# A change to a kernel

A Trainium2 kernel in Tile for eight cores. Each change is traced through the code before it is run; then its result is given, and at the end why.

## The inputs

From the reference program:

~~~python
D_MODEL = 1024
BATCH = 1
SEQ = 512
DEPTH = 2
GRID_W = 64
CTX_LEN = 256
EPS = 1e-6
CONV_DIM = 512
CONV_K = 31
MLSTM_HEADS = 4
MLSTM_DIM = 1024
MLSTM_HEAD_DIM = MLSTM_DIM // MLSTM_HEADS
MLSTM_CHUNK = 64
M_INIT = -1e30
ATTN_HEADS = 8
ATTN_KV_HEADS = 2
ATTN_GROUP = ATTN_HEADS // ATTN_KV_HEADS
ATTN_HEAD_DIM = 64
ATTN_DIM = ATTN_HEADS * ATTN_HEAD_DIM
KV_DIM = ATTN_KV_HEADS * ATTN_HEAD_DIM
Q_BLOCK = 128
ROPE_THETA = 10000.0
D_FF = 2816
FFN_CONV_K = 3
N_BRANCH = 3
IN_SIZES = (2 * CONV_DIM, 3 * MLSTM_DIM, MLSTM_DIM, 4 * MLSTM_HEADS, ATTN_DIM, KV_DIM, KV_DIM, N_BRANCH * D_MODEL)
N_IN = sum(IN_SIZES)
kernel_name = "hybrid_conv_mlstm_gqa_prefix_dit_block"
_drawn_inputs = setup_float32
def setup_float32(seed: int = 0) -> dict:
    key = jax.random.key(0)
    ks = jax.random.split(key, 32)
    f32 = jnp.float32
    D = D_MODEL
    L = DEPTH
    def nrm(i, shape, scale):
        return jax.random.normal(ks[i], shape, f32) * scale
    fb = jnp.linspace(3.0, 6.0, MLSTM_HEADS, dtype=f32)
    zh = jnp.zeros((MLSTM_HEADS,), f32)
    gate_base = jnp.concatenate([zh, fb, zh, fb])
    return {
        "x": nrm(0, (BATCH, SEQ, D), 1.0),
        "c": nrm(1, (BATCH, D), 1.0),
        "ctx": nrm(2, (BATCH, CTX_LEN, D), 1.0),
        "c_ctx": nrm(3, (D,), 1.0),
        "ada_w": nrm(4, (L, D, 6 * D), 0.5 * D ** -0.5),
        "ada_b": nrm(5, (L, 6 * D), 0.02),
        "norm1_w": 1.0 + nrm(6, (L, D), 0.02),
        "norm2_w": 1.0 + nrm(7, (L, D), 0.02),
        "w_in": nrm(8, (L, D, N_IN), D ** -0.5),
        "branch_gate_b": nrm(9, (L, N_BRANCH * D), 0.02),
        "conv_dw_w": nrm(10, (L, CONV_K, CONV_DIM), CONV_K ** -0.5),
        "conv_dw_b": nrm(11, (L, CONV_DIM), 0.02),
        "conv_ln_w": 1.0 + nrm(12, (L, CONV_DIM), 0.02),
        "conv_ln_b": nrm(13, (L, CONV_DIM), 0.02),
        "w_conv_out": nrm(14, (L, CONV_DIM, D), CONV_DIM ** -0.5),
        "mlstm_gate_b": gate_base + nrm(15, (L, 4 * MLSTM_HEADS), 0.1),
        "mlstm_norm_w": 1.0 + nrm(16, (L, MLSTM_DIM), 0.02),
        "w_mlstm_out": nrm(17, (L, MLSTM_DIM, D), MLSTM_DIM ** -0.5),
        "q_norm_w": 1.0 + nrm(18, (L, ATTN_HEAD_DIM), 0.02),
        "k_norm_w": 1.0 + nrm(19, (L, ATTN_HEAD_DIM), 0.02),
        "w_attn_out": nrm(20, (L, ATTN_DIM, D), ATTN_DIM ** -0.5),
        "w_out": nrm(21, (L, D, D), D ** -0.5),
        "ffn_w_up": nrm(22, (L, D, 2 * D_FF), D ** -0.5),
        "ffn_conv_w": nrm(23, (L, FFN_CONV_K, 2 * D_FF), FFN_CONV_K ** -0.5),
        "ffn_conv_b": nrm(24, (L, 2 * D_FF), 0.02),
        "ffn_w_down": nrm(25, (L, D_FF, D), D_FF ** -0.5),
    }
def setup_float32(seed=0):
    import zlib
    import numpy as np
    out = dict(_drawn_inputs(seed))
    spreads = {}
    factors = {'norm1_w': 7.08,
     'norm2_w': 6.32,
     'branch_gate_b': 8.0,
     'conv_dw_b': 8.0,
     'conv_ln_w': 8.0,
     'conv_ln_b': 8.0,
     'mlstm_norm_w': 8.0,
     'q_norm_w': 8.0,
     'k_norm_w': 8.0,
     'ffn_conv_b': 6.809}
    for name, (base, spread) in spreads.items():
        noise = np.random.default_rng([zlib.crc32(name.encode()), seed]).standard_normal(out[name].shape)
        drawn = base * np.exp(spread * noise) if base else spread * noise
        out[name] = jnp.asarray(drawn.astype(out[name].dtype))
    for name, factor in factors.items():
        out[name] = (out[name] * factor).astype(out[name].dtype)
    return out
def setup_inputs():
    return {k: jnp.asarray(v).astype(jnp.bfloat16) for k, v in setup_float32(0).items()}
~~~

## The kernel

This version passes the check below.

~~~python
import numpy as np
import ml_dtypes
import concourse.bass as bass
from concourse import mybir
BF = mybir.dt.bfloat16
H = mybir.dt.float16
F32 = mybir.dt.float32
ACTF = mybir.ActivationFunctionType
ALU = mybir.AluOpType
AXX = mybir.AxisListType.X
RG = [list(range(8))]
ALL8 = ("core_a", "core_b", "hbm")
EPS = 1e-6
P = 128
BIG = 1e30
A_N1, A_N2, A_ADAB, A_C, A_CC = 0, 8, 16, 22, 30
NA = 38
R_BGB, R_LNW, R_LNB, R_CDB, R_QK, R_FW, R_FB, R_DW, R_MN = 0, 3, 7, 11, 12, 13, 31, 37, 68
NB = 69
C_Q, C_K, C_V, C_AV, C_G, C_AQ, C_AK, C_CA, C_CG, C_MO, C_BG = (
    0, 256, 512, 640, 704, 720, 784, 848, 912, 976, 1104)
NWI = 1488
def input_shard_spec():
    return {
        "x": (None, ALL8, None),
        "ctx": (None, ALL8, None),
        "ada_w": (None, None, ALL8),
        "ada_b": (None, ALL8),
        "conv_dw_w": (None, None, ALL8),
        "conv_dw_b": (None, ALL8),
    }
def _constants():
    i = np.arange(P)
    ident = np.eye(P, dtype=np.float32)
    tri_f = (i[:, None] <= i[None, :]).astype(np.float32)
    tri_b = (i[:, None] >= i[None, :]).astype(np.float32)
    msk_f = np.where(tri_f > 0, 0.0, BIG).astype(np.float32)
    msk_b = np.where(tri_b > 0, 0.0, BIG).astype(np.float32)
    row = np.repeat(np.arange(8, dtype=np.float32), 64)
    col = np.tile(np.arange(64, dtype=np.float32), 8)
    inv = (10000.0 ** (-np.arange(16, dtype=np.float32) / 16)).astype(np.float32)
    ang = np.concatenate([row[:, None] * inv, col[:, None] * inv], axis=-1)
    cos = np.tile(np.cos(ang).T, (4, 1)).astype(np.float32)
    sin = np.tile(np.sin(ang).T, (4, 1)).astype(np.float32)
    f32 = np.concatenate([ident, tri_f, tri_b, msk_f, msk_b], axis=1)
    cs16 = np.concatenate([cos, sin], axis=1).astype(np.float16)
    bf = ml_dtypes.bfloat16
    eye2 = (i[:, None] % 64 == np.arange(64)[None, :]).astype(np.float32)
    rot = np.zeros((P, P), np.float32)
    for m in range(P):
        b, j = m // 64 * 64, m % 64
        if j < 32:
            rot[b + j + 32, m] = -1.0
        else:
            rot[b + j - 32, m] = 1.0
    bones = (i[:, None] // 64 == i[None, :] // 64).astype(np.float32)
    ones = np.ones((P, P), np.float32)
    b16 = np.concatenate([ident, eye2, rot, bones, ones], axis=1).astype(bf)
    sel = np.zeros((8, P, 4), np.float32)
    for c in range(8):
        sel[c, :, c // 2] = 1.0
    return f32, b16, sel, cs16
def kernel(tc, ins, outs):
    nc = tc.nc
    V, S, G, T, SP = nc.vector, nc.scalar, nc.gpsimd, nc.tensor, nc.sync
    pid = SP.partition_id()
    f32c, b16c, selc, cs16c = _constants()
    d_f32 = nc.inline_tensor(f32c, name="cst_f32")
    d_b16 = nc.inline_tensor(b16c, name="cst_b16")
    d_sel = nc.inline_tensor(selc.reshape(8 * P, 4), name="cst_sel")
    d_cs = nc.inline_tensor(cs16c, name="cst_cs")
    import contextlib
    es = contextlib.ExitStack()
    with es:
        es.enter_context(nc.allow_low_precision(reason="16-bit stages feeding 16-bit matmuls"))
        cp = es.enter_context(tc.sbuf_pool(name="const", bufs=1))
        wp = es.enter_context(tc.sbuf_pool(name="weights", bufs=1))
        ap_ = es.enter_context(tc.sbuf_pool(name="acts", bufs=1))
        rp = es.enter_context(tc.sbuf_pool(name="rot", bufs=2))
        psA = es.enter_context(tc.psum_pool(name="psA", bufs=4))
        psB = es.enter_context(tc.psum_pool(name="psB", bufs=4))
        def pa(name="pa"):
            return psA.tile([P, 512], F32, name=name, tag="A")
        def pb(name="pb"):
            return psB.tile([P, 512], F32, name=name, tag="B")
        def bcast(ap, axis, n):
            a = ap.unsqueeze(axis)
            shp = list(a.shape)
            shp[axis] = n
            return a.broadcast_to(shp)
        def v8(ap, n):
            return ap.rearrange("p (r t) -> p r t", t=n)
        def set_log():
            S.preload_act_table_set("natural_log_exp_and_others")
        def set_silu():
            S.preload_act_table_set("silu_and_others")
        def after(first, then):
            tc.add_manual_dep(first.ins, then.ins.name,
                              mybir.DependencyInfo(mybir.DependencyClass.Sync, mybir.DependencyReason.DATA),
                              reason="keep weight loads out of the exchange")
        wa, va, vb, wi, wg16, wca, wml, wo, wu, wd = {}, {}, {}, {}, {}, {}, {}, {}, {}, {}
        def load_ada(l):
            wa[l] = wp.tile([P, 8, 768], BF, name=f"wa{l}", tag=f"X{l}")
            SP.dma_start(out=wa[l][:], in_=ins["ada_w"][l].rearrange("(k p) n -> p k n", p=P))
        def load_va(l, q):
            t = cp.tile([NA, P], BF, name=f"va{l}")
            va[l] = t
            for r, n, src in ([(A_C, 8, ins["c"][0]), (A_CC, 8, ins["c_ctx"])] if l == 0 else []) + [
                    (A_ADAB, 6, ins["ada_b"][l]), (A_N1, 8, ins["norm1_w"][l]), (A_N2, 8, ins["norm2_w"][l])]:
                q.dma_start(out=t[r:r + n, :], in_=src.rearrange("(r n) -> r n", n=P))
        def load_vb(l):
            t = vb[l]
            def ld(r, n, src, w=P):
                SP.dma_start(out=t[r:r + n, 0:w], in_=src)
            ld(R_CDB, 1, ins["conv_dw_b"][l:l + 1, :], 64)
            ld(R_DW, 31, ins["conv_dw_w"][l], 64)
            ld(R_BGB, 3, ins["branch_gate_b"][l].rearrange("(r n) -> r n", r=3)[:, bass.ds(pid * P, P)])
            ld(R_MN, 1, ins["mlstm_norm_w"][l:l + 1, bass.ds(pid * P, P)])
            SP.dma_start(out=t[R_QK:R_QK + 1, 0:64], in_=ins["q_norm_w"][l:l + 1, :])
            SP.dma_start(out=t[R_QK:R_QK + 1, 64:128], in_=ins["k_norm_w"][l:l + 1, :])
            ld(R_LNW, 4, ins["conv_ln_w"][l].rearrange("(r n) -> r n", n=P))
            ld(R_LNB, 4, ins["conv_ln_b"][l].rearrange("(r n) -> r n", n=P))
            for h in range(2):
                for b in range(3):
                    w = P if b < 2 else 96
                    o = h * 2816 + b * P
                    ld(R_FW + (h * 3 + b) * 3, 3, ins["ffn_conv_w"][l][:, bass.ds(pid * 352 + o, w)], w)
                o = h * 2816
                ld(R_FB + h * 3, 2, ins["ffn_conv_b"][l][bass.ds(pid * 352 + o, 256)].rearrange("(r n) -> r n", n=P))
                ld(R_FB + h * 3 + 2, 1, ins["ffn_conv_b"][l:l + 1, bass.ds(pid * 352 + o + 256, 96)], 96)
        def load_win(l):
            t = wp.tile([P, 8, NWI], BF, name=f"wi{l}", tag="wi")
            wi[l] = t
            w = ins["w_in"][l]
            def ld(c0, n, off):
                SP.dma_start(out=t[:, :, c0:c0 + n],
                             in_=w[:, bass.ds(off, n)].rearrange("(k p) n -> p k n", p=P))
            h = pid // 2
            kv = pid // 4
            ld(C_CA, 64, pid * 64)
            ld(C_CG, 64, pid * 64 + 512)
            ld(C_MO, 128, pid * 128 + 4096)
            for i in range(3):
                ld(C_BG + 128 * i, 128, pid * 128 + (5904 + 1024 * i))
            g = wp.tile([P, 8, 16], BF, name=f"wg{l}", tag="wg")
            wg16[l] = g
            SP.dma_start(out=g[:], in_=w[:, 5120:5136].rearrange("(k p) n -> p k n", p=P))
            ld(C_V, 128, pid * 128 + 3072)
            ld(C_AV, 64, kv * 64 + 5776)
            ld(C_AQ, 64, pid * 64 + 5136)
            ld(C_AK, 64, kv * 64 + 5648)
            ld(C_Q, 256, h * 256 + 1024)
            ld(C_K, 256, h * 256 + 2048)
        def load_wca(l):
            wca[l] = wp.tile([P, 8, 1024], BF, name=f"wca{l}", tag="X0")
            d = SP.dma_start(out=wca[l][:, 0:4], in_=ins["w_attn_out"][l].rearrange("(k p) n -> p k n", p=P))
            SP.dma_start(out=wca[l][:, 4:8], in_=ins["w_conv_out"][l].rearrange("(k p) n -> p k n", p=P))
            return d
        def load_wml(l):
            wml[l] = wp.tile([P, 8, 1024], BF, name=f"wml{l}", tag="X1")
            return SP.dma_start(out=wml[l][:], in_=ins["w_mlstm_out"][l].rearrange("(k p) n -> p k n", p=P))
        def load_wo(l):
            wo[l] = wp.tile([P, 8, 1024], BF, name=f"wo{l}", tag="X2")
            return SP.dma_start(out=wo[l][:], in_=ins["w_out"][l].rearrange("(k p) n -> p k n", p=P))
        def load_ffn(l):
            wu[l] = wp.tile([P, 8, 704], BF, name=f"wu{l}", tag="wu")
            for h in range(2):
                d = SP.dma_start(out=wu[l][:, :, 352 * h:352 * h + 352],
                                 in_=ins["ffn_w_up"][l][:, bass.ds(pid * 352 + 2816 * h, 352)].rearrange("(k p) n -> p k n", p=P))
            wd[l] = wp.tile([P, 3, 1024], BF, name=f"wd{l}", tag="wd")
            SP.dma_start(out=wd[l][:, 0:2, :],
                         in_=ins["ffn_w_down"][l][bass.ds(pid * 352, 256), :].rearrange("(k p) n -> p k n", p=P))
            SP.dma_start(out=wd[l][0:96, 2, :], in_=ins["ffn_w_down"][l][bass.ds(pid * 352 + 256, 96), :])
            return d
        cb = cp.tile([P, 576], BF, name="cb")
        cf = cp.tile([P, 640], F32, name="cf")
        cs16 = cp.tile([P, 1024], H, name="cs16")
        xn = ap_.tile([96, 1024], BF, name="xn", tag="rs")
        sel = cp.tile([P, 4], F32, name="sel")
        gb16 = cp.tile([P, 2, 16], BF, name="gb16")
        for l in range(2):
            vb[l] = cp.tile([P, P], BF, name=f"vb{l}")
            V.memset(vb[l][:], 0.0)
        SP.dma_start(out=cb[:], in_=d_b16[:, :])
        load_va(0, S)
        SP.dma_start(out=xn[0:32], in_=ins["ctx"][0])
        SP.dma_start(out=xn[32:96], in_=ins["x"][0])
        load_ada(0)
        SP.dma_start(out=sel[:], in_=d_sel[bass.ds(pid * P, P), :])
        gbf = ins["mlstm_gate_b"].rearrange("l n -> (l n)").unsqueeze(0).broadcast_to([P, 32])
        SP.dma_start(out=gb16[:].rearrange("p l n -> p (l n)"), in_=gbf)
        load_win(0)
        load_vb(0)
        SP.dma_start(out=cf[:], in_=d_f32[:, :])
        SP.dma_start(out=cs16[:], in_=d_cs[:, :])
        load_ada(1)
        load_va(1, SP)
        load_wo(0)
        load_ffn(0)
        load_vb(1)
        ident, eye2, rot, bones, ones = (cb[:, 0:128], cb[:, 128:192], cb[:, 192:320], cb[:, 320:448], cb[:, 448:576])
        identf, tri, msk = cf[:, 0:128], (cf[:, 128:256], cf[:, 256:384]), (cf[:, 384:512], cf[:, 512:640])
        cosT, sinT = cs16[:, 0:512], cs16[:, 512:1024]
        eps = cp.tile([P, 1], F32, name="eps")
        V.memset(eps[:], EPS)
        onesf = cp.tile([P, P], F32, name="onesf")
        V.memset(onesf[:], 1.0)
        zero6 = cp.tile([P, 6], F32, name="zero6")
        V.memset(zero6[:], 0.0)
        st = cp.tile([P, 6, 64], F32, name="st")
        G.memset(st[:], 0.0)
        mr = cp.tile([64, 768], F32, name="mr")
        G.memset(mr[:], 0.0)
        NU = 15 + 256 + 15 + 512 + 16
        ub = cp.tile([P, NU], H, name="ub")
        G.memset(ub[:], 0.0)
        avt = cp.tile([P, 6, P], H, name="avt")
        G.memset(avt[:], 1.0)
        vv = cp.tile([P, 6, 130], H, name="vv")
        G.memset(vv[:], 1.0)
        kta = cp.tile([P, 768], H, name="kta")
        G.memset(kta[:], 1.0)
        qta = cp.tile([P, 768], H, name="qta")
        warm = cp.tile([P, 6], F32, name="warm")
        G.partition_broadcast(warm[:], zero6[0:1, :])
        xt = cp.tile([P, 8, 96], F32, name="xt")
        pst = psA.tile([P, 8, 96], BF, name="pst", tag="A")
        for k in range(8):
            T.transpose(pst[:, k, :], xn[0:96, k * P:(k + 1) * P], ident[0:96, 0:96])
        V.tensor_copy(xt[:], pst[:])
        vta, vt, wdg, mods, A1, A2, gbs = {}, {}, {}, {}, {}, {}, {}
        def rsqrt_act(out, in_, scale):
            S.activation(out, in_, ACTF.Ln, bias=eps[0:in_.shape[0], :], scale=scale)
            S.activation(out, out, ACTF.Exp, scale=-0.5)
        def prep_va(l):
            n = NA if l == 0 else A_C
            ps = psA.tile([P, P], BF, name="psva", tag="A")
            T.transpose(ps[:, 0:n], va[l][0:n, :], ident[0:n, 0:n])
            vta[l] = cp.tile([P, NA], F32, name=f"vta{l}")
            V.tensor_copy(vta[l][:, 0:n], ps[:, 0:n])
        def prep_vb(l):
            ps = psA.tile([P, P], BF, name="psvb", tag="A")
            T.transpose(ps[:], vb[l][:], ident)
            t = cp.tile([P, P], F32, name=f"vt{l}")
            vt[l] = t
            V.tensor_copy(t[:], ps[:])
            V.tensor_scalar(t[0:64, R_QK:R_QK + 1], t[0:64, R_QK:R_QK + 1], 0.125, None, ALU.mult)
            V.tensor_scalar(t[:, R_BGB:R_BGB + 3], t[:, R_BGB:R_BGB + 3], 0.5, None, ALU.mult)
            V.tensor_scalar(t[:, R_MN:R_MN + 1], t[:, R_MN:R_MN + 1], 0.5, None, ALU.mult)
            w2 = cp.tile([P, 16], F32, name=f"w2{l}")
            V.memset(w2[:], 0.0)
            V.tensor_scalar(w2[0:64, 0:16], t[0:64, R_DW:R_DW + 31:2], 0.5, None, ALU.mult)
            V.tensor_scalar(w2[64:128, 0:15], t[0:64, R_DW + 1:R_DW + 31:2], 0.5, None, ALU.mult)
            wdg[l] = cp.tile([P, 16, 64], BF, name=f"wdg{l}", tag="wdg")
            V.tensor_tensor(wdg[l][:], bcast(eye2, 1, 16), bcast(w2[:], 2, 64), ALU.mult)
        def prep_gates(l):
            tmp = rp.tile([P, 8, 4, 4], F32, name="gtmp", tag="w512", bufs=2)
            V.tensor_tensor(tmp[:].rearrange("p k a h -> p (k a) h"),
                            wg16[l][:].rearrange("p k (a h) -> p (k a) h", h=4),
                            bcast(sel[:], 1, 32), ALU.mult)
            V.tensor_reduce(wi[l][:, :, C_G:C_G + 4], tmp[:], AXX, ALU.add)
            tmp2 = rp.tile([P, 4, 4], F32, name="gtmp2")
            V.tensor_tensor(tmp2[:], gb16[:, l].rearrange("p (a h) -> p a h", h=4), bcast(sel[:], 1, 4), ALU.mult)
            gbs[l] = cp.tile([P, 4], F32, name=f"gbs{l}")
            V.tensor_reduce(gbs[l][:], tmp2[:], AXX, ALU.add)
        def exchange(out, in_, stream=None, **kw):
            with tc.collective(replica_groups=RG, shared_outs=[out], sems=1, stream=stream) as cc:
                (recv,) = cc.sems
                inc = cc.remote_dma_broadcast_einops(out, in_, remote_sem=recv, **kw)
                cc.wait_inc(recv, inc, acquire=[out])
        silu = cp.tile([P, 8, 4], H, name="silu")
        def prep_silu():
            cT = vta[0][:, A_C:A_C + 16].rearrange("p (v k) -> p k v", v=2)
            ce = cp.tile([P, 8, 2], F32, name="ce")
            V.tensor_scalar(ce[:], cT, -80.0, None, ALU.max)
            S.activation(ce[:], ce[:], ACTF.Exp, scale=-1.0)
            V.tensor_scalar(ce[:], ce[:], 1.0, None, ALU.add)
            V.reciprocal(ce[:], ce[:])
            V.tensor_tensor(ce[:], cT, ce[:], ALU.mult)
            V.tensor_copy(silu[:, :, 0:2], ce[:])
            V.tensor_tensor(silu[:, :, 2:4], ce[:], silu[:, :, 0:2], ALU.subtract)
        def ada(l):
            ps = pa("psada")
            for i in range(6):
                for k in range(8):
                    T.matmul(ps[:, 4 * i:4 * i + 4], wa[l][:, k, i * P:(i + 1) * P], silu[:, k, :],
                             start=(k == 0), stop=(k == 7))
            ms = cp.tile([P, 6, 2], F32, name=f"ms{l}")
            p3 = ps[:, 0:24].rearrange("p (i v) -> p i v", v=4)
            V.tensor_tensor(ms[:], p3[:, :, 2:4], bcast(vta[l][:, A_ADAB:A_ADAB + 6], 2, 2), ALU.add)
            V.tensor_tensor(ms[:], ms[:], p3[:, :, 0:2], ALU.add)
            gm = cp.tile([P, 8, 12], F32, name=f"gm{l}")
            exchange(gm[:], ms[:].rearrange("p i v -> p (i v)"), stream="m", repeat="R p f -> S p R f")
            m = gm[:].rearrange("p r w -> p (r w)").rearrange("p (c k v) -> p c k v", c=6, k=8)
            mods[l] = m
            for D, c, r in ((A1, 1, A_N1), (A2, 4, A_N2)):
                D[l] = cp.tile([P, 8, 2], F32, name=f"A{c}{l}")
                V.scalar_tensor_tensor(D[l][:], m[:, c], 1.0, bcast(vta[l][:, r:r + 8], 2, 2), ALU.add, ALU.mult)
        def norm_gather(l, which, t0):
            Tn = 96 - t0
            g = ap_.tile([P, 8, 8, Tn], H, name=f"G{which}{l}", tag="g")
            sq = rp.tile([P, 8, 96], BF, name="sq", tag="b96", bufs=3)
            ps = pa("psn")
            for hf in range(2):
                hs = slice(4 * hf, 4 * hf + 4)
                S.activation(sq[:, hs, 0:Tn], xt[:, hs, t0:96], ACTF.Square)
                for k in range(4 * hf, 4 * hf + 4):
                    T.matmul(ps[:, 0:Tn], ones, sq[:, k, 0:Tn], start=(k == 0), stop=(k == 7))
            r = rp.tile([P, 96], F32, name="rn")
            rsqrt_act(r[:, 0:Tn], ps[:, 0:Tn], 1.0 / 1024)
            hs_ = rp.tile([P, 8, Tn], H, name=f"hs{Tn}", tag="b96", bufs=3)
            V.tensor_tensor(hs_[:], xt[:, :, t0:96], bcast(r[:, 0:Tn], 1, 8), ALU.mult)
            exchange(g[:], hs_[:], repeat="R p k t -> S p R k t")
            return g
        def affine(l, which, g, A, shc, t0):
            Tn = 96 - t0
            m = mods[l]
            gl = []
            for k in range(8):
                t = ap_.tile([P, 768], H, name=f"gl{which}{l}{k}", tag=f"gl{k}")
                last = V.tensor_scalar(v8(t[:, 256:768], 64), g[:, :, k, 32 - t0:Tn], A[:, k, 0:1], m[:, shc, k, 0:1],
                                       ALU.mult, ALU.add)
                gl.append(t)
            if t0 == 0:
                for k in range(8):
                    last = V.tensor_scalar(v8(gl[k][:, 0:256], 32), g[:, :, k, 0:32], A[:, k, 1:2], m[:, shc, k, 1:2],
                                           ALU.mult, ALU.add)
            return gl, last
        set_log()
        g_first = norm_gather(0, 1, 0)
        prep_va(0)
        prep_silu()
        ada(0)
        load_wca(0)
        def layer(l, g):
            want = l == 0
            t0 = 0 if want else 32
            Tn = 96 - t0
            xs, cs_ = slice(32 - t0, Tn), slice(0, 32 - t0)
            W = wi[l]
            set_silu()
            gl, aff = affine(l, 1, g, A1[l], 0, 0)
            if not want:
                after(aff, load_ffn(1))
                load_wo(1)
            prep_vb(l)
            def proj(c0, n, do_c=True, pool=pa):
                px = pool("px")
                for k in range(8):
                    T.matmul(px[0:n, :], W[:, k, c0:c0 + n], gl[k][:, 256:768], start=(k == 0), stop=(k == 7))
                pc = None
                if do_c:
                    pc = pool("pc")
                    for k in range(8):
                        T.matmul(pc[0:n, 0:256], W[:, k, c0:c0 + n], gl[k][:, 0:256], start=(k == 0), stop=(k == 7))
                return px, pc
            snd = ap_.tile([P, 8, 6, Tn], H, name=f"snd{l}", tag="g")
            rx = ap_.tile([P, 8, 6, Tn], H, name=f"rx{l}", tag="q23")
            px, pc = proj(C_CA, 128, want)
            segs = [(px, 286, 512, xs, 64)]
            if want:
                segs.append((pc, 15, 256, cs_, 32))
            for ps, o, n, *_ in segs:
                e = rp.tile([P, 512], H, name="ce_", tag="b512", bufs=6)
                S.activation(e[0:64, 0:n], ps[64:128, 0:n], ACTF.Tanh, scale=0.5)
                V.scalar_tensor_tensor(ub[0:64, o:o + n], e[0:64, 0:n], 1.0, ps[0:64, 0:n], ALU.add, ALU.mult)
                V.tensor_copy(ub[64:128, o - 1:o - 1 + n], ub[0:64, o:o + n])
            for i in range(4):
                px, pc = proj(C_MO + 128 * i, 128, want)
                bias = 0.0 if i == 0 else vt[l][:, R_BGB + i - 1:R_BGB + i]
                S.activation(snd[:, :, 2 + i, xs], v8(px[:], 64), ACTF.Tanh, scale=0.5, bias=bias)
                if want:
                    S.activation(snd[:, :, 2 + i, cs_], v8(pc[:, 0:256], 32), ACTF.Tanh, scale=0.5, bias=bias)
                w = vt[l][:, R_MN:R_MN + 1] if i == 0 else 0.5
                V.tensor_scalar(snd[:, :, 2 + i, :], snd[:, :, 2 + i, :], w, w, ALU.mult, ALU.add)
            exchange(rx[:, :, 2:6, :], snd[:, :, 2:6, :], stream="c", rearrange="R p S b t -> S p R b t")
            prep_gates(l)
            gt = ap_.tile([P, 6, 4], F32, name=f"gt{l}", tag="gt")
            for pr in range(3):
                ps = pb("psvg")
                for j in range(2):
                    b = pr * 2 + j
                    for k in range(8):
                        T.matmul(ps[:, 196 * j:196 * j + 196], gl[k][:, b * P:(b + 1) * P], W[:, k, C_V:C_V + 196], start=(k == 0), stop=(k == 7))
                p3 = ps[:, 0:392].rearrange("p (j c) -> p j c", j=2)
                V.tensor_tensor(gt[:, 2 * pr:2 * pr + 2, :], p3[:, :, 192:196], bcast(gbs[l][:], 1, 2), ALU.add)
                S.copy(vv[:, 2 * pr:2 * pr + 2, 0:128], p3[:, :, 0:128])
                V.tensor_copy(avt[:, 2 * pr:2 * pr + 2, 64:128], p3[:, :, 128:192])
            set_log()
            fpre = gt[:, :, 1:4:2]
            lf = ap_.tile([P, 2, 6], F32, name=f"lf{l}", tag="lf")
            lfv = lf[:].rearrange("p d b -> p b d")
            t1 = ap_.tile([P, 6, 2], F32, name=f"t1{l}", tag="t1")
            S.activation(t1[:], fpre, ACTF.Abs)
            S.activation(t1[:], t1[:], ACTF.Exp, scale=-1.0)
            S.activation(t1[:], t1[:], ACTF.Ln, bias=1.0)
            V.scalar_tensor_tensor(lfv, fpre, 0.0, t1[:], ALU.min, ALU.subtract)
            aqk = proj(C_AQ, 128, True, pb)
            asq = []
            for ps, n in zip(aqk, (512, 256)):
                sq = rp.tile([P, 512], BF, name="asq", tag="b512", bufs=6)
                S.activation(sq[:, 0:n], ps[:, 0:n], ACTF.Square)
                asq.append(sq)
            psc = pb("psc")
            for d in range(2):
                T.matmul(psc[:, 6 * d:6 * d + 6], tri[d], lf[:, d, :], start=True, stop=True)
            T.matmul(psc[:, 12:24], onesf[:], lf[:].rearrange("p d b -> p (d b)"), start=True, stop=True)
            tot = ap_.tile([P, 2, 6], F32, name=f"tot{l}", tag="tot")
            V.tensor_copy(tot[:].rearrange("p d b -> p (d b)"), psc[:, 12:24])
            ex = ap_.tile([P, 2, 6], F32, name=f"ex{l}", tag="ex")
            V.tensor_tensor_scan(ex[:, 0, :], tot[:, 0, :], zero6[:], 0.0, ALU.add, ALU.add)
            V.tensor_tensor_scan(ex[:, 1, 1::-1], tot[:, 1, 1::-1], zero6[:, 0:2], 0.0, ALU.add, ALU.add)
            V.tensor_tensor_scan(ex[:, 1, 5:1:-1], tot[:, 1, 5:1:-1], zero6[:, 0:4], ex[:, 1, 0:1], ALU.add, ALU.add)
            V.tensor_tensor(ex[:], ex[:], tot[:], ALU.subtract)
            fc = ap_.tile([P, 2, 6], F32, name=f"fc{l}", tag="fc")
            V.tensor_tensor(fc[:], psc[:, 0:12].rearrange("p (d b) -> p d b", d=2), ex[:], ALU.add)
            aa = ap_.tile([P, 2, 6], F32, name=f"aa{l}", tag="aa")
            V.tensor_tensor(aa[:], gt[:, :, 0:4:2].rearrange("p b d -> p d b"), fc[:], ALU.subtract)
            V.tensor_copy(st[:, :, 0:64:32], aa[:].rearrange("p d b -> p b d"))
            ar = []
            for sq, n in zip(asq, (512, 256)):
                p2 = pb("p2") if n == 512 else pa("p2")
                T.matmul(p2[:, 0:n], bones, sq[:, 0:n], start=True, stop=True)
                r = rp.tile([P, 512], F32, name="ar", tag="w512", bufs=2)
                rsqrt_act(r[:, 0:n], p2[:, 0:n], 1.0 / 64)
                ar.append(r)
            ay = []
            for ps, r, n in zip(aqk, ar, (512, 256)):
                y = rp.tile([P, 512], H, name="ay", tag="b512", bufs=6)
                V.scalar_tensor_tensor(y[:, 0:n], ps[:, 0:n], vt[l][:, R_QK:R_QK + 1], r[:, 0:n], ALU.mult, ALU.mult)
                ay.append(y)
            qt = ap_.tile([P, 2, 768], H, name=f"qt{l}", tag="qt")
            kt = ap_.tile([P, 2, 768], H, name=f"kt{l}", tag="kt")
            def project_q(j):
                px, pc = proj(C_Q + 128 * j, 128, want)
                S.copy(qt[:, j, 256:768], px[:])
                if want:
                    S.copy(qt[:, j, 0:256], pc[:, 0:256])
            def project_k(j):
                px, pc = proj(C_K + 128 * j, 128)
                V.tensor_scalar(kt[:, j, 256:768], px[:], 1.0 / 16, None, ALU.mult)
                S.mul(kt[:, j, 0:256], pc[:, 0:256], 1.0 / 16)
            project_q(0)
            rs = ap_.tile([64, 768], F32, name=f"rs{l}", tag="rs")
            for b0, nb in ((0, 2), (2, 4)):
                ps = pb("psr")
                for j in range(nb):
                    T.transpose(ps[0:64, j * P:(j + 1) * P], st[:, b0 + j, :], identf)
                V.tensor_copy(rs[0:33, b0 * P:(b0 + nb) * P], ps[0:33, 0:nb * P])
            V.tensor_tensor_scan(mr[0:1, :], rs[0:1, :], rs[0:1, :], -1e30, ALU.max, ALU.max)
            V.tensor_tensor_scan(mr[32:33, 255::-1], rs[32:33, 255::-1], rs[32:33, 255::-1], -1e30, ALU.max, ALU.max)
            V.tensor_tensor_scan(mr[32:33, 767:255:-1], rs[32:33, 767:255:-1], rs[32:33, 767:255:-1], mr[32:33, 0:1],
                                 ALU.max, ALU.max)
            mb = []
            for d in range(2):
                t = ap_.tile([P, 768], F32, name=f"mb{d}{l}", tag=f"mb{d}")
                G.partition_broadcast(t[:], mr[32 * d:32 * d + 1, :])
                mb.append(t)
            y = ay[0]
            p3 = pb("p3")
            T.matmul(p3[:], rot, y[:], start=True, stop=True)
            a = rp.tile([P, 512], H, name="ac", tag="b512", bufs=6)
            V.tensor_tensor(a[:], y[:], cosT, ALU.mult)
            b = rp.tile([P, 512], F32, name="as", tag="w512", bufs=2)
            V.tensor_tensor(b[:], p3[:], sinT, ALU.mult)
            V.tensor_tensor(qta[0:64, 256:768], a[0:64], b[0:64], ALU.add)
            V.tensor_tensor(kta[0:64, 256:768], a[64:128], b[64:128], ALU.add)
            V.tensor_copy(qta[0:64, 0:256], ay[1][0:64, 0:256])
            V.tensor_copy(kta[0:64, 0:256], ay[1][64:128, 0:256])
            project_q(1)
            project_k(0)
            psm = pb("psmt")
            for b in range(6):
                T.transpose(psm[:, 64 * b:64 * b + 64], mr[:, b * P:(b + 1) * P], identf[0:64, 0:64])
            emc = ap_.tile([P, 2, 6], F32, name=f"emc{l}", tag="emc")
            V.tensor_tensor(emc[:], psm[:, 0:384].rearrange("p (b w) -> p w b", w=64)[:, 0:64:32, :], fc[:], ALU.add)
            V.tensor_scalar(emc[:], emc[:], -80.0, None, ALU.max)
            S.activation(emc[:], emc[:], ACTF.Exp, scale=-1.0)
            project_k(1)
            if want:
                load_wml_after = None
            PT = {}
            def weights(lo, nq, tile_):
                PT[lo] = tile_
                n = nq * P
                q0 = lo // P
                for sb in range(q0 + nq):
                    i = sb - q0
                    for d in range(2):
                        bias = aa[:, d, sb:sb + 1]
                        o = tile_[:, d, sb, :]
                        if i < 0:
                            S.activation(o[:, 0:n], mb[d][:, lo:lo + n], ACTF.Exp, scale=-1.0, bias=bias)
                            continue
                        dg = rp.tile([P, P], F32, name="dg", tag="dg", bufs=4)
                        V.scalar_tensor_tensor(dg[:], mb[d][:, lo + i * P:lo + (i + 1) * P], bias, msk[d], ALU.subtract, ALU.max)
                        S.activation(o[:, i * P:(i + 1) * P], dg[:], ACTF.Exp, scale=-1.0)
                        oa, ob = ((i + 1) * P, n) if d == 0 else (0, i * P)
                        if ob > oa:
                            S.activation(o[:, oa:ob], mb[d][:, lo + oa:lo + ob], ACTF.Exp, scale=-1.0, bias=bias)
            def scores(lo, nq):
                n = nq * P
                q0 = lo // P
                for sb in range(q0 + nq):
                    p1 = pa("ms")
                    for j in range(2):
                        T.matmul(p1[:, 0:n], kt[:, j, sb * P:(sb + 1) * P], qt[:, j, lo:lo + n], start=(j == 0), stop=(j == 1))
                    i = sb - q0
                    for d in range(2):
                        a, b = (0, n) if i < 0 else ((i * P, n) if d == 0 else (0, (i + 1) * P))
                        o = PT[lo][:, d, sb, a:b]
                        V.tensor_tensor(o, p1[:, a:b], o, ALU.mult)
            def readout(lo, nq):
                q0 = lo // P
                pt_ = psB.tile([P, 512], BF, name="pht", tag="B")
                for i in range(nq):
                    tb = q0 + i
                    ps = pb("num")
                    for d in range(2):
                        if d == 0:
                            sbs = list(range(tb + 1))
                        elif lo:
                            sbs = [0, 1] + list(range(tb, 6))
                        else:
                            sbs = list(range(tb, 2))
                        for sb in sbs:
                            T.matmul(ps[:, 129 * d:129 * d + 129], PT[lo][:, d, sb, i * P:(i + 1) * P], vv[:, sb, 0:129],
                                     start=(sb == sbs[0]), stop=(sb == sbs[-1]))
                    dn = rp.tile([P, 2], F32, name="dnm", bufs=4)
                    S.activation(dn[:], ps[:, 128:258:129], ACTF.Abs)
                    V.tensor_tensor(dn[:], dn[:], emc[:, :, tb], ALU.max)
                    V.reciprocal(dn[:], dn[:])
                    h0 = rp.tile([P, P], F32, name="h0", tag="dg", bufs=4)
                    S.activation(h0[:], ps[:, 0:128], ACTF.Copy, scale=dn[:, 0:1])
                    h1 = rp.tile([P, P], BF, name="h1", bufs=2)
                    V.scalar_tensor_tensor(h1[:], ps[:, 129:257], dn[:, 1:2], h0[:], ALU.mult, ALU.add)
                    T.transpose(pt_[:, i * P:(i + 1) * P], h1[:], ident)
                tt, tn = (xs, 64) if lo else (cs_, 32)
                V.tensor_copy(snd[:, :, 1, tt].bitcast(BF), v8(pt_[:, 0:nq * P], tn))
            weights(256, 4, ap_.tile([P, 2, 6, 512], H, name=f"PTx{l}", tag="q01"))
            if want:
                weights(0, 2, ap_.tile([P, 2, 2, 256], H, name=f"PTc{l}", tag="ptc"))
            nm = ap_.tile([P, 6], F32, name=f"nm{l}", tag="nm")
            for qb in range(0 if want else 2, 6):
                p1 = pa("s1")
                T.matmul(p1[:, 0:256], qta[0:64, qb * P:(qb + 1) * P], kta[0:64, 0:256], start=True, stop=True)
                V.reduce_max(nm[:, qb:qb + 1], p1[:, 0:256], AXX)
                if qb >= 2:
                    p2 = pb("s2")
                    T.matmul(p2[:], qta[0:64, qb * P:(qb + 1) * P], kta[0:64, 256:768], start=True, stop=True)
                    t = rp.tile([P, 1], F32, name="nm2")
                    V.reduce_max(t[:], p2[:], AXX)
                    V.tensor_tensor(nm[:, qb:qb + 1], nm[:, qb:qb + 1], t[:], ALU.max)
            for _, o, n, tt, tn in segs:
                ps = pb("pcv")
                for j in range(16):
                    T.matmul(ps[0:64, 0:n], wdg[l][:, j, :], ub[:, o - 15 + 2 * j:o - 15 + 2 * j + n],
                             start=(j == 0), stop=(j == 15))
                S.activation(snd[0:64, :, 0, tt], v8(ps[0:64, 0:n], tn), ACTF.Identity, bias=vt[l][0:64, R_CDB:R_CDB + 1])
            exchange(rx[0:64, :, 0, :], snd[0:64, :, 0, :], stream="c", rearrange="R p S t -> S p R t")
            pr_ = pb("pnm")
            for j in range(4):
                T.transpose(pr_[0:1, j * P:(j + 1) * P], nm[:, 2 + j:3 + j], identf)
            V.tensor_scalar(qta[64:65, 256:768], pr_[0:1, 0:512], -1.0, None, ALU.mult)
            if want:
                pr_ = pb("pnm")
                for j in range(2):
                    T.transpose(pr_[0:1, j * P:(j + 1) * P], nm[:, j:j + 1], identf)
                V.tensor_scalar(qta[64:65, 0:256], pr_[0:1, 0:256], -1.0, None, ALU.mult)
            scores(256, 4)
            for lo, b0, nb in ((256, 2, 4), (0, 0, 2)):
                if lo == 0 and not want:
                    continue
                n = nb * P
                po = pb("po")
                kbs = 6 if lo else 2
                for kb in range(kbs):
                    p1 = pa("sT")
                    T.matmul(p1[:, 0:n], kta[0:65, kb * P:(kb + 1) * P], qta[0:65, lo:lo + n], start=True, stop=True)
                    pe = rp.tile([P, 512], H, name="pexp", tag="b512", bufs=6)
                    S.activation(pe[:, 0:n], p1[:, 0:n], ACTF.Exp)
                    T.matmul(po[:, 0:n], avt[:, kb, :], pe[:, 0:n], start=(kb == 0), stop=(kb == kbs - 1))
                dn = rp.tile([P, 512], F32, name="dn", tag="w512", bufs=2)
                S.activation(dn[64:128, 0:n], po[0:64, 0:n], ACTF.Ln)
                S.activation(dn[64:128, 0:n], dn[64:128, 0:n], ACTF.Exp, scale=-1.0)
                tt, tn = (xs, 64) if lo else (cs_, 32)
                V.tensor_tensor(snd[64:128, :, 0, tt], v8(po[64:128, 0:n], tn), v8(dn[64:128, 0:n], tn), ALU.mult)
            exchange(rx[64:128, :, 0, :], snd[64:128, :, 0, :], stream="a", rearrange="R p S t -> S p R t")
            if want:
                scores(0, 2)
                readout(0, 2)
            readout(256, 4)
            exchange(rx[:, :, 1, :], snd[:, :, 1, :], stream="h", rearrange="R p S t -> S p R t")
            if want:
                prep_va(1)
                ada(1)
                load_wml(0)
                load_win(1)
            ps = pa("psl")
            for r in range(8):
                T.matmul(ps[:, 0:Tn], ones[0:64, :], rx[0:64, r, 0, :], start=(r == 0), stop=(r == 7))
            mu = rp.tile([P, 96], F32, name="mu")
            V.tensor_scalar(mu[:, 0:Tn], ps[:, 0:Tn], 1.0 / 512, None, ALU.mult)
            xc = rp.tile([P, 4, 96], F32, name="xc", tag="t96", bufs=4)
            for j in range(2):
                V.tensor_tensor(xc[64 * j:64 * j + 64, :, 0:Tn], rx[0:64, j:8:2, 0, :], bcast(mu[0:64, 0:Tn], 1, 4), ALU.subtract)
            sq = rp.tile([P, 4, 96], BF, name="sqc", tag="b96", bufs=3)
            S.activation(sq[:, :, 0:Tn], xc[:, :, 0:Tn], ACTF.Square)
            ps = pa("psl2")
            for r in range(4):
                T.matmul(ps[:, 0:Tn], ones, sq[:, r, 0:Tn], start=(r == 0), stop=(r == 3))
            rl = rp.tile([P, 96], F32, name="rl")
            rsqrt_act(rl[:, 0:Tn], ps[:, 0:Tn], 1.0 / 512)
            at = rp.tile([P, 4, 96], H, name="at", tag="b96", bufs=3)
            for j in range(2):
                V.tensor_copy(at[64 * j:64 * j + 64, :, 0:Tn], rx[64:128, j:8:2, 0, :])
            V.tensor_tensor(xc[:, :, 0:Tn], xc[:, :, 0:Tn], bcast(rl[:, 0:Tn], 1, 4), ALU.mult)
            V.tensor_tensor(xc[:, :, 0:Tn], xc[:, :, 0:Tn], bcast(vt[l][:, R_LNW:R_LNW + 4], 2, Tn), ALU.mult)
            V.tensor_tensor(xc[:, :, 0:Tn], xc[:, :, 0:Tn], bcast(vt[l][:, R_LNB:R_LNB + 4], 2, Tn), ALU.add)
            zc = rp.tile([P, 4, 96], F32, name="zc", tag="t96", bufs=4)
            V.tensor_scalar(zc[:, :, 0:Tn], xc[:, :, 0:Tn], -40.0, None, ALU.max)
            S.activation(zc[:, :, 0:Tn], zc[:, :, 0:Tn], ACTF.Exp, scale=-1.0)
            S.activation(zc[:, :, 0:Tn], zc[:, :, 0:Tn], ACTF.Ln, bias=1.0)
            S.activation(zc[:, :, 0:Tn], zc[:, :, 0:Tn], ACTF.Exp, scale=-1.0)
            yc = rp.tile([P, 4, 96], H, name="yc", tag="yc", bufs=1)
            V.tensor_tensor(yc[:, :, 0:Tn], xc[:, :, 0:Tn], zc[:, :, 0:Tn], ALU.mult)
            def branch(pool, w, k0, nk, src, half):
                ps = pool("br")
                for j in range(4):
                    c0 = (half * 4 + j) * P
                    for r in range(nk):
                        T.matmul(ps[:, j * Tn:(j + 1) * Tn], w[:, k0 + r, c0:c0 + P], src[:, r, 0:Tn],
                                 start=(r == 0), stop=(r == nk - 1))
                return ps
            def gated(ps, half, i):
                t = rp.tile([P, 4, 96], F32, name=f"mt{i}", tag="t96", bufs=4)
                V.tensor_tensor(t[:, :, 0:Tn], ps[:, 0:4 * Tn].rearrange("p (j t) -> p j t", j=4),
                                rx[:, half * 4:half * 4 + 4, 3 + i, :], ALU.mult)
                return t
            bra = [branch(pb, wca[l], 0, 4, at, half) for half in range(2)]
            brc = [branch(pb, wca[l], 4, 4, yc, half) for half in range(2)]
            hm = rx[:, :, 1, :].bitcast(BF)
            sq = rp.tile([P, 8, 96], BF, name="sqm", tag="b96", bufs=3)
            S.activation(sq[:, :, 0:Tn], hm, ACTF.Square)
            y = ap_.tile([P, 8, 96], F32, name=f"ym{l}", tag="rs")
            V.tensor_tensor(y[:, :, 0:Tn], hm, rx[:, :, 2, :], ALU.mult)
            ps = pa("psm")
            for r in range(8):
                T.matmul(ps[:, (r // 2) * Tn:(r // 2 + 1) * Tn], ones, sq[:, r, 0:Tn], start=(r % 2 == 0), stop=(r % 2 == 1))
            rm = rp.tile([P, 4, 96], F32, name="rm", tag="t96", bufs=4)
            rsqrt_act(rm[:, :, 0:Tn], ps[:, 0:4 * Tn].rearrange("p (h t) -> p h t", h=4), 1.0 / 256)
            ymb = rp.tile([P, 8, 96], H, name="ymb", tag="b96", bufs=3)
            y4 = y[:].rearrange("p (h j) t -> p h j t", j=2)
            m4 = ymb[:].rearrange("p (h j) t -> p h j t", j=2)
            for j in range(2):
                V.tensor_tensor(m4[:, :, j, 0:Tn], y4[:, :, j, 0:Tn], rm[:, :, 0:Tn], ALU.mult)
            mg = rp.tile([P, 8, 96], H, name="mg", tag="b96", bufs=3)
            brm = [branch(pa, wml[l], 0, 8, ymb, half) for half in range(2)]
            part = []
            for half in range(2):
                ta, tb_ = gated(bra[half], half, 2), gated(brc[half], half, 0)
                V.tensor_tensor(ta[:, :, 0:Tn], ta[:, :, 0:Tn], tb_[:, :, 0:Tn], ALU.add)
                part.append(ta)
            for half in range(2):
                tm = gated(brm[half], half, 1)
                V.tensor_tensor(mg[:, half * 4:half * 4 + 4, 0:Tn], tm[:, :, 0:Tn], part[half][:, :, 0:Tn], ALU.add)
            def residual(ps, half, c):
                p4 = ps[:, 0:4 * Tn].rearrange("p (j t) -> p j t", j=4)
                hs = slice(half * 4, half * 4 + 4)
                t = rp.tile([P, 4, 96], F32, name="rst", tag="t96", bufs=4)
                for v, s in ((0, xs), (1, cs_)):
                    if s.stop > s.start:
                        V.tensor_tensor(t[:, :, s], p4[:, :, s], bcast(mods[l][:, c, hs, v], 2, s.stop - s.start), ALU.mult)
                V.tensor_tensor(xt[:, hs, t0:96], xt[:, hs, t0:96], t[:, :, 0:Tn], ALU.add)
            for half in range(2):
                residual(branch(pa, wo[l], 0, 8, mg, half), half, 2)
            g2 = norm_gather(l, 2, t0)
            set_silu()
            gl, aff = affine(l, 2, g2, A2[l], 3, t0)
            if want:
                after(aff, load_wca(1))
                load_wml(1)
            act01 = ap_.tile([P, 2, 768], BF, name=f"act01{l}", tag="qt")
            act2 = ap_.tile([P, 1, 768], BF, name=f"act2{l}", tag="kt")
            act = [act01[:, 0, :], act01[:, 1, :], act2[:, 0, :]]
            fsegs = [(256, 512)] + ([(0, 256)] if want else [])
            for i in range(3):
                n = P if i < 2 else 96
                if i != 1:
                    full = [ap_.tile([P, 768], F32, name=f"fy{hh}{i}{l}", tag=f"mb{hh}") for hh in range(2)]
                    bufs = {256: [f[:, 256:768] for f in full], 0: [f[:, 0:256] for f in full]}
                else:
                    half_ = ap_.tile([P, 768], F32, name=f"fyc{l}", tag="rs")
                    bufs = {256: [rp.tile([P, 512], F32, name=f"fyx{hh}", tag="w512", bufs=2) for hh in range(2)],
                            0: [half_[:, 0:256], half_[:, 256:512]]}
                for lo, w in fsegs:
                    ys = []
                    for hh in range(2):
                        ps = pa("psu")
                        for k in range(8):
                            c0 = hh * 352 + i * P
                            T.matmul(ps[0:n, 0:w], wu[l][:, k, c0:c0 + n], gl[k][:, lo:lo + w], start=(k == 0), stop=(k == 7))
                        y = bufs[lo][hh]
                        cw = R_FW + (hh * 3 + i) * 3
                        S.activation(y[0:n, 0:w], ps[0:n, 0:w], ACTF.Identity, scale=vt[l][0:n, cw + 1:cw + 2],
                                     bias=vt[l][0:n, R_FB + hh * 3 + i:R_FB + hh * 3 + i + 1])
                        V.scalar_tensor_tensor(y[0:n, 1:w], ps[0:n, 0:w - 1], vt[l][0:n, cw:cw + 1], y[0:n, 1:w],
                                               ALU.mult, ALU.add)
                        V.scalar_tensor_tensor(y[0:n, 0:w - 1], ps[0:n, 1:w], vt[l][0:n, cw + 2:cw + 3], y[0:n, 0:w - 1],
                                               ALU.mult, ALU.add)
                        ys.append(y)
                    S.activation(ys[1][0:n, 0:w], ys[1][0:n, 0:w], ACTF.Silu)
                    V.tensor_tensor(act[i][0:n, lo:lo + w], ys[0][0:n, 0:w], ys[1][0:n, 0:w], ALU.mult)
            snd2 = ap_.tile([P, 2, 8, 4, Tn], BF, name=f"snd2{l}", tag="q01")
            rx2 = ap_.tile([P, 2, 8, 4, Tn], BF, name=f"rx2{l}", tag="q23")
            for p in range(2):
                for j in range(4):
                    c0 = (p * 4 + j) * P
                    for lo, w in fsegs:
                        ps = pb("psd")
                        for i in range(3):
                            n = P if i < 2 else 96
                            T.matmul(ps[:, 0:w], wd[l][0:n, i, c0:c0 + P], act[i][0:n, lo:lo + w], start=(i == 0), stop=(i == 2))
                        if lo:
                            S.copy(snd2[:, p, :, j, xs], v8(ps[:, 0:w], 64))
                        else:
                            V.tensor_copy(snd2[:, p, :, j, cs_], v8(ps[:, 0:w], 32))
                exchange(rx2[:, p], snd2[:, p], stream="ca"[p], rearrange="R p S b t -> S p R b t")
            set_log()
            for p in range(2):
                ps = pa("pss")
                for r in range(8):
                    T.matmul(ps[:, 0:4 * Tn], ident, rx2[:, p, r].rearrange("p b t -> p (b t)"), start=(r == 0), stop=(r == 7))
                residual(ps, p, 5)
        layer(0, g_first)
        layer(1, norm_gather(1, 1, 0))
        os_ = ap_.tile([64, 1024], BF, name="os", tag="rs")
        for half in range(2):
            ps = pb("pso2")
            for j in range(4):
                T.transpose(ps[0:64, j * P:(j + 1) * P], xt[:, half * 4 + j, 32:96], identf)
            V.tensor_copy(os_[:, half * 512:(half + 1) * 512], ps[0:64, :])
        og = wp.tile([64, 8, 1024], BF, name="og", tag="X0")
        exchange(og[:], os_[:], repeat="R p f -> S p R f")
        SP.dma_start(out=outs[0][0].rearrange("(r p) d -> p r d", p=64), in_=og[:])
~~~

## The check

Each version is built for the chip and then run in the instruction-level simulator with its race detector on. The run must end, and the outputs must be finite and agree with the reference within bounds. A version can fail by a data race, a semaphore race, a deadlock, NaN or inf, wrong values, a read of memory that it has not written, or a refusal by the build. The simulator fills memory that was never written with NaN and refuses most reads of bytes that still belong to an earlier tile. Tile gives a tile its slot at its first write; tiles of one tag take their slots in the order in which the code first writes them, while other ready work may be reordered; a deadlock over slots is found when the kernel is built. The race detector takes semaphore waits and drains, with what follows from them, as order. Queue order serves between TensorE's matmuls and transposes, except in the row-tile case below; on another engine it does not order a compute instruction's write after an earlier compute instruction's read, whatever the distance. It also counts as data races, when nothing orders them, two engines on one PSUM bank and 32-partition quadrant, reads included; two matmuls from different row tiles of one tiling mode into one bank and quadrant; and two Pool instructions in which different Q7 cores both read or both write the same 16 partitions, the cores being counted from each operand's start partition. A wait on an engine's compute instruction covers its earlier compute instructions. Most reads of SBUF or PSUM bytes last written under another tensor's name are refused, padding included.

## Change 1, to the kernel above

~~~diff
--- before.py
+++ after.py
@@ -62,7 +62,7 @@
     return f32, b16, sel, cs16
 def kernel(tc, ins, outs):
     nc = tc.nc
-    V, S, G, T, SP = nc.vector, nc.scalar, nc.gpsimd, nc.tensor, nc.sync
+    V, G, T, SP = nc.vector, nc.gpsimd, nc.tensor, nc.sync
     pid = SP.partition_id()
     f32c, b16c, selc, cs16c = _constants()
     d_f32 = nc.inline_tensor(f32c, name="cst_f32")
@@ -90,10 +90,30 @@
             return a.broadcast_to(shp)
         def v8(ap, n):
             return ap.rearrange("p (r t) -> p r t", t=n)
+        nosync = mybir.DependencyInfo(mybir.DependencyClass.NoSync, mybir.DependencyReason.DATA)
+        class Act:
+            load, phase = None, []
+            def _do(self, i):
+                if self.load is not None:
+                    tc.add_manual_dep(self.load.ins, i.ins.name, nosync, reason="table order")
+                self.phase.append(i)
+                return i
+            def table(self, name):
+                i = nc.scalar.preload_act_table_set(name)
+                for j in self.phase:
+                    tc.add_manual_dep(j.ins, i.ins.name, nosync, reason="table order")
+                self.load, self.phase = i, []
+            def activation(self, *a, **k):
+                return self._do(nc.scalar.activation(*a, **k))
+            def copy(self, *a, **k):
+                return self._do(nc.scalar.copy(*a, **k))
+            def mul(self, *a, **k):
+                return self._do(nc.scalar.mul(*a, **k))
+        S = Act()
         def set_log():
-            S.preload_act_table_set("natural_log_exp_and_others")
+            S.table("natural_log_exp_and_others")
         def set_silu():
-            S.preload_act_table_set("silu_and_others")
+            S.table("silu_and_others")
         def after(first, then):
             tc.add_manual_dep(first.ins, then.ins.name,
                               mybir.DependencyInfo(mybir.DependencyClass.Sync, mybir.DependencyReason.DATA),
@@ -182,7 +202,7 @@
             vb[l] = cp.tile([P, P], BF, name=f"vb{l}")
             V.memset(vb[l][:], 0.0)
         SP.dma_start(out=cb[:], in_=d_b16[:, :])
-        load_va(0, S)
+        load_va(0, nc.scalar)
         SP.dma_start(out=xn[0:32], in_=ins["ctx"][0])
         SP.dma_start(out=xn[32:96], in_=ins["x"][0])
         load_ada(0)
~~~

### Trace

1. The diff by hunk.
 - Hunk 1: `S` is no longer `nc.scalar` in the tuple.
 - Hunk 2: `nosync`, class `Act` and `S = Act()` are added. `_do` adds a NoSync edge from the last table load to each `activation`, `copy` and `mul`. `table` adds an edge from every recorded instruction of the phase to the new load. `set_log` and `set_silu` now call `S.table`.
 - Hunk 3: `load_va(0, S)` becomes `load_va(0, nc.scalar)`.
 - No shape, tile, bank, pool tag, index or semaphore is altered in any hunk.

2. Is each name defined before use, with every method used on `S` present? `S = Act()` stands before `set_log`, `rsqrt_act` and `layer`, and closures resolve it at call time. The uses are `S.activation`, `S.copy` (`vv`, `qt`, `snd2`), `S.mul` (`kt`) and the two set functions. The only DMA through `S` was `load_va(0, S)`, which now receives `nc.scalar`; `load_va(1, SP)` is untouched. No method is missing.

3. Does the class-level `phase = []` leak state? The first call on `S` is `set_log()` just before `norm_gather(0, 1, 0)`. The loop over `phase` runs zero times, then `self.load, self.phase = i, []` creates an instance list. No activation precedes it, so `load` is never None in `_do`. Only one `Act` exists, so sharing cannot occur.

4. Is the dependency call well formed? `after` uses `tc.add_manual_dep(first.ins, then.ins.name, DependencyInfo(...), reason=...)`. The new calls have the same argument order, with `NoSync` as the class. The source is always traced earlier than the target, and the target has just been traced, as with `after(aff, load_wca(1))`. That `preload_act_table_set` returns an object with `.ins` is not visible in the printed lines; this stays a small residual risk.

5. First trips by hand. Load L1 (log) gets no in-edges. `norm_gather(0,1,0)` gives Square, Square, Ln, Exp, each with an edge from L1; `prep_silu` gives one more Exp. `layer(0)` traces L2 (silu) with edges from those five. The two `ce_` Tanh, eight `snd` Tanh (four trips, px and pc) and three `vv` copies follow L2: 13 instructions. L3 (log) takes 13 edges. In the middle, L4 (silu) takes every log-phase activation through `norm_gather(l, 2, t0)`. At the end, layer 1's last `set_log` collects the FFN's Identity and Silu instructions and the `snd2` copies. Each edge runs forward in code order.

6. Can forward edges still make a cycle with slots? Take the earliest unscheduled instruction in code order. All edge sources precede it, so only a slot can hold it. Tiles of a tag are first written in code order, so no later tile can have taken its slot early. The question becomes whether code order alone fits each pool; if the old version relied on running a later reader early, an edge could block it.

7. Tag B, 4 slots. `psvg` three times, each read within its trip. `aqk` holds two, `psc` one, `p2` one: four live. `psc` is last read by `fc`, before `p2`; `aqk` by `ay`, before `psr`. Then `p3` and `psmt` are read at once. In `readout`, `pht` plus `num` is two. `bra` plus `brc` is four; `brm` uses tag A, and `gated` frees the four before `psd`. It fits.

8. Tag A, 4 slots. `proj` holds two, and the first `px` and `pc` live through the `ce_` loop. `p2` for n=256 is one. At `brm`, the `psm` tile has been read by `rsqrt_act`, and two `br` tiles are live until `gated`. Each `psu` is read within its half. It fits.

9. Rotating SBUF tags. `b512`, six slots: `ce_` 2, `asq` 2, `ay` 2, then `ac` seventh, by which point `ce_` has been consumed in the silu phase. `w512`, two: `gtmp`, `ar`, `ar`, `as`, `dn`, `dn`, `fyx`, `fyx`; the `ar` tiles are read by `ay` before `as` begins. `t96`, four: `xc`, `zc`, `rm`, `ta`, then `tb` takes `xc`'s place after `yc`; when `tm` starts, `ta` and `ta` are live with two `tb` released. `b96`, three: `sqc`, `at`, `sqm`, `ymb`, `mg`, where `sqc` and `at` are already read. `dg`, four: `weights` ends before `h0` starts. All fit in code order.

10. Single-slot tags. `g`: G is read by `affine` before `snd` is written, and `snd` is sent by the "h" exchange before the second G. `q01`: `PTx` is read by `readout` before `snd2`. `rs`: `xn`, `rs`, `ym`, `fyc` run in sequence, layer 0's `fyc` ending before layer 1's `rs`. `X0`: `wa0` is read by `ada(0)` before `load_wca(0)`. No tag needs a later instruction to free an earlier slot, so step 6 gives progress.

11. Does NoSync weaken a needed wait? The edges join a table load, which has no tile operand, with ScalarE instructions, never two activations directly. Data waits between activations and other engines still come from tile accesses. The Trainium skill states that ScalarE's queue is strict FIFO, so the scheduled order is the load order. No buffer access or increment is removed, so races stay as Tile orders them.

12. Could a function land in the wrong set? The log phases use Square, Ln, Exp, Abs, Copy, Identity; the silu phases use Tanh, Identity, Silu and copies. The Trainium skill says a missing function gives garbage without a fault, normally prevented by a back-end pass. The edges only bind instructions to their intended phase.

13. Could cores diverge across an exchange? All eight trace the same program with the same edges, and `exchange` is unchanged with its own `recv` and `wait_inc`. No waiting order differs by core.

14. Weighing: no certain fault was found. The riskiest addition is the phase barrier on ScalarE against slot allocation, closed by all edges running forward in `table` and `_do` and by tags fitting in code order. What remains is the unseen return value of `preload_act_table_set`. The forecast is that the version passes.

Verdict before the run: it passes the check (chance of passing: 88 in 100).

### Result

The version deadlocked.

~~~text
concourse.bass_interp.DeadlockException: Deadlock detected!
Tile wca0_335 (needed by I-336, InstDMACopy from kernel.py::176) is waiting for a slot of tag 'X0' of pool 'weights' (bufs=1); all of that tag's slots are held by wa0_133.
Tile wml0_1151 (needed by I-1152, InstDMACopy from kernel.py::181) is waiting for a slot of tag 'X1' of pool 'weights' (bufs=1); all of that tag's slots are held by wa1_172.
Tile wi1_1153 (needed by I-1154, InstDMACopy from kernel.py::156) is waiting for a slot of tag 'wi' of pool 'weights' (bufs=1); all of that tag's slots are held by wi0_137.
Tile wo1_1836 (needed by I-1837, InstDMACopy from kernel.py::184) is waiting for a slot of tag 'X2' of pool 'weights' (bufs=1); all of that tag's slots are held by wo0_178.
If the tiles on a line above must be live at the same time, raise bufs= for their tag or give some of them another tag.
Core 0, ins I-237, InstLoadActFuncSet from kernel.py::102 deadlocked waiting for instruction I-241, InstActivation from kernel.py::107 to start in instruction I-237
Core 0, ins I-237, InstLoadActFuncSet from kernel.py::102 deadlocked waiting for instruction I-252, InstActivation from kernel.py::107 to start in instruction I-237
Core 0, ins I-241, InstActivation from kernel.py::107 deadlocked waiting for instruction I-338, InstLoadActFuncSet from kernel.py::102 to start in instruction I-241
Core 0, ins I-242, InstMatmult from kernel.py::328 deadlocked waiting for instruction I-241, InstActivation from kernel.py::107 to complete in instruction I-242
Core 0, ins I-243, InstMatmult from kernel.py::328 deadlocked waiting for instruction I-241, InstActivation from kernel.py::107 to complete in instruction I-243
Core 0, ins I-243, InstMatmult from kernel.py::328 deadlocked waiting for instruction I-242, InstMatmult from kernel.py::328 to start in instruction I-243
Core 0, ins I-244, InstMatmult from kernel.py::328 deadlocked waiting for instructi
~~~

## Trying a fix

I-242, a matmul reading `sq`, waits for activation I-241: the message names the waiter first. It also says table load I-237 waits for I-241 and I-252, and I-241 waits for the next load, I-338. So the first argument of `add_manual_dep` waits for the instruction named second. `_do` passes `self.load.ins` first and `table` passes `j.ins` first, so both new edges run backwards. The phase's first Square, I-241, then needs I-338, which likely stands behind later phases in the same way. `wa0` keeps `X0`, and the four slot lines follow from the stall. The print is cut after I-244. A repair must pass the later instruction first in both calls. `after` has the same slip, harmless until now, and needs the same swap.

~~~diff
--- before.py
+++ after.py
@@ -96,5 +96,5 @@
             def _do(self, i):
                 if self.load is not None:
-                    tc.add_manual_dep(self.load.ins, i.ins.name, nosync, reason="table order")
+                    tc.add_manual_dep(i.ins, self.load.ins.name, nosync, reason="table order")
                 self.phase.append(i)
                 return i
@@ -102,5 +102,5 @@
                 i = nc.scalar.preload_act_table_set(name)
                 for j in self.phase:
-                    tc.add_manual_dep(j.ins, i.ins.name, nosync, reason="table order")
+                    tc.add_manual_dep(i.ins, j.ins.name, nosync, reason="table order")
                 self.load, self.phase = i, []
             def activation(self, *a, **k):
@@ -116,5 +116,5 @@
             S.table("silu_and_others")
         def after(first, then):
-            tc.add_manual_dep(first.ins, then.ins.name,
+            tc.add_manual_dep(then.ins, first.ins.name,
                               mybir.DependencyInfo(mybir.DependencyClass.Sync, mybir.DependencyReason.DATA),
                               reason="keep weight loads out of the exchange")
~~~

Each activation now waits for its earlier load, and each load for the activations traced before it, so every table edge follows code order. The tags fit in that order: `B` peaks at four tiles, `t96` at four, `b96` at three. New risk lies in `after`: the loads of `wca[1]` and `wu[1]` now wait for the affine, whose inputs need neither, so no cycle forms. A slot stall hidden by the first fault remains possible but unlikely. Chance of passing: 86 in 100.

The patched version passed the check.

The run confirms the three swaps together; the `after` hunk was not tested alone, and the patched version was not run on a chip. The patch cures the fault, giving up any start of two loads before `aff`. Of `wu[1]` and `wca[1]`, `after` holds one DMA each; the others may still start before `aff`. "`t96` at four, `b96` at three": in code order three and one. "likely stands behind later phases" guesses at left-out lines.

## Why change 1 failed

In `tc.add_manual_dep(a, b.name, ...)`, `a` waits for `b`; the printed deadlock lines show it, and the passing run bears it out.

The cycle closes without any phase after layer 0's first silu phase. By the `_do` line, the silu load of layer 0 waits for the Tanh activations that should follow it. Those need `gl`, which needs the first exchange. The exchange sends `hs_`, which needs `r` and so the `psn` matmuls, and these read the `sq` that the first Square writes. That Square, by the `table` line, waits for the same silu load. No number of slots would help, so the advice on `bufs=` cures nothing.

Before the change no `add_manual_dep` edge joined a table load to an activation. The reversed edge in `after` closed no cycle, because the load it made `aff` wait for needs nothing from `aff`: the earlier holders of `wu` and `X0` are read out before it.

On a chip. The build stops while the instructions are being ordered, so no program exists and nothing reaches a chip.

The trace in hindsight. Step 4 went wrong. It checked "the same argument order" against `after` and took "The source is always traced earlier than the target" to mean that the source runs first. The name `after(first, then)` was trusted; its use in the passing kernel proves only that those edges close no cycle.

Step 5's counts, five and 13, are right, but "Load L1 (log) gets no in-edges" is false: by the `_do` line L1 waits for all five activations of its phase. "Each edge runs forward in code order" is false too, so step 6's progress argument fails and step 14 rests on it. Step 12's "The edges only bind instructions to their intended phase" is false for the failing version: its edges ask each activation to start before its own load and after the next one. In the patched version these statements about direction hold, the one about L1 among them. Step 7's "four live" for `aqk`, `psc` and `p2` is three in code order, since `psc` is last read before `p2` is written; `bra` and `brc` are what bring tag `B` to four. The slot counts of steps 7 to 10 do not bear on the cycle.

To carry over. When a change adds `tc.add_manual_dep` edges, establish which argument waits from evidence of what the call does, not from a helper's parameter names or from its use in a kernel that happens to pass. Then write out, for one load, its first activation and the next load, who waits for whom, and follow the data dependencies round for a cycle.
